# A change to a kernel

A Trainium2 kernel in Tile. Each change is traced through the code before it is run; then its result is given, and at the end why.

## The inputs

From the reference program:

~~~python
D_MODEL = 1024
BATCH = 1
SEQ = 512
DEPTH = 2
N_MIXERS = 2
CHUNK = 64
RMS_EPS = 1e-6
RWKV_HEAD = 64
RWKV_HEADS = D_MODEL // RWKV_HEAD
DECAY_LORA = max(32, int(round(1.8 * D_MODEL ** 0.5 / 32)) * 32)
A_LORA = max(32, int(round(1.8 * D_MODEL ** 0.5 / 32)) * 32)
GATE_LORA = max(32, int(round(0.6 * D_MODEL ** 0.8 / 32)) * 32)
GN_EPS = 64e-5
N_SHIFT_MIX = 6
SGU_BLOCK = 128
D_SGU = D_MODEL
SGU_GROUPS = 8
SGU_GROUP_DIM = D_SGU // SGU_GROUPS
LN_EPS = 1e-5
D_FF = -(-8 * D_MODEL // (3 * 256)) * 256
N_A = (DEPTH + 1) // N_MIXERS + (0 if N_MIXERS == 2 else 0)
N_B = DEPTH // N_MIXERS
kernel_name = "rwkv7_sgu_interleaved_sandwich_trunk"
_drawn_inputs = setup_inputs
def setup_inputs(seed: int = 0) -> dict:
    key = jax.random.key(seed)
    ks = jax.random.split(key, 32)
    D = D_MODEL
    nrm = lambda k, shape, scale: jax.random.normal(k, shape, jnp.float32) * scale
    return {
        "x": nrm(ks[0], (BATCH, SEQ, D), 1.0),
        "norm_gains": 1.0 + nrm(ks[1], (DEPTH, 4, D), 0.1),
        "rwkv_mix": jax.random.uniform(ks[2], (N_A, N_SHIFT_MIX, D), jnp.float32),
        "rwkv_w_rkv": nrm(ks[3], (N_A, 3, D, D), D ** -0.5),
        "rwkv_w0": jax.random.uniform(ks[4], (N_A, D), jnp.float32, -6.5, -1.5),
        "rwkv_w1": nrm(ks[5], (N_A, D, DECAY_LORA), D ** -0.5),
        "rwkv_w2": nrm(ks[6], (N_A, DECAY_LORA, D), 0.5 * DECAY_LORA ** -0.5),
        "rwkv_a0": nrm(ks[7], (N_A, D), 0.1),
        "rwkv_a1": nrm(ks[8], (N_A, D, A_LORA), D ** -0.5),
        "rwkv_a2": nrm(ks[9], (N_A, A_LORA, D), 0.5 * A_LORA ** -0.5),
        "rwkv_g1": nrm(ks[10], (N_A, D, GATE_LORA), D ** -0.5),
        "rwkv_g2": nrm(ks[11], (N_A, GATE_LORA, D), GATE_LORA ** -0.5),
        "rwkv_k_k": 0.85 + nrm(ks[12], (N_A, D), 0.05),
        "rwkv_k_a": 1.0 + nrm(ks[13], (N_A, D), 0.05),
        "rwkv_r_k": -0.04 + nrm(ks[14], (N_A, RWKV_HEADS, RWKV_HEAD), 0.02),
        "rwkv_gn_w": 1.0 + nrm(ks[15], (N_A, D), 0.1),
        "rwkv_gn_b": nrm(ks[16], (N_A, D), 0.02),
        "rwkv_w_o": nrm(ks[17], (N_A, D, D), D ** -0.5),
        "sgu_w_in": nrm(ks[18], (N_B, D, 2 * D_SGU), D ** -0.5),
        "sgu_b_in": nrm(ks[19], (N_B, 2 * D_SGU), 0.02),
        "sgu_ln_w": 1.0 + nrm(ks[20], (N_B, D_SGU), 0.1),
        "sgu_ln_b": nrm(ks[21], (N_B, D_SGU), 0.02),
        "sgu_ws": nrm(ks[22], (N_B, SGU_GROUPS, SGU_BLOCK, SGU_BLOCK), SGU_BLOCK ** -0.5),
        "sgu_bs": 1.0 + nrm(ks[23], (N_B, SGU_GROUPS, SGU_BLOCK), 0.1),
        "sgu_w_out": nrm(ks[24], (N_B, D_SGU, D), D_SGU ** -0.5),
        "ffn_w_gate": nrm(ks[25], (DEPTH, D, D_FF), D ** -0.5),
        "ffn_w_up": nrm(ks[26], (DEPTH, D, D_FF), D ** -0.5),
        "ffn_w_down": nrm(ks[27], (DEPTH, D_FF, D), D_FF ** -0.5),
    }
def setup_inputs(seed=0):
    import zlib
    import numpy as np
    out = dict(_drawn_inputs(seed))
    spreads = {}
    factors = {'rwkv_w1': 3.001,
     'rwkv_w2': 2.974,
     'rwkv_gn_b': 2.967,
     'sgu_b_in': 4.129,
     'sgu_ln_b': 7.808}
    for name, (base, spread) in spreads.items():
        noise = np.random.default_rng([zlib.crc32(name.encode()), seed]).standard_normal(out[name].shape)
        drawn = base * np.exp(spread * noise) if base else spread * noise
        out[name] = __import__('jax').numpy.asarray(drawn.astype(out[name].dtype))
    for name, factor in factors.items():
        out[name] = (out[name] * factor).astype(out[name].dtype)
    return out
~~~

## The kernel

This version passes the check below. Parts that the changes do not touch are left out, as marked.

~~~python
from contextlib import ExitStack
import concourse.bass as bass
import concourse.tile as tile
from concourse import mybir
from concourse.masks import make_identity
F32 = mybir.dt.float32
F32R = mybir.dt.float32r
I32 = mybir.dt.int32
AF = mybir.ActivationFunctionType
ALU = mybir.AluOpType
P = 128
T = 512
D = 1024
KT = D // P
TT = T // P
H2 = 8
C = 64
NC = T // C
DFF = 2816
NJ = DFF // P
RMS_EPS = 1e-6
GN_EPS = 64e-5
LN_EPS = 1e-5
LN_HALF = -0.6931471805599453
BANKS_RWKV = dict(pa=(0,), pl=(1, 2), pt=(3, 4), pb=(5, 6), pe=(0, 7, 3, 4), us=(0,), yp=(7,), mp=(5,), pf=(6,),
                  h0=(1, 3, 5, 7), h1=(2, 4, 0, 6), tr=(1, 2))
BANKS_F0 = dict(tr=(1, 2), gu=(3, 4, 7, 6), R=(3, 4), Q=(5, 0), Z=(7, 6), h0=(1, 2, 4, 0), h1=(3, 5, 7, 6))
BANKS_SGU = dict(tr=(1, 2), pa=(3, 5, 7, 6), h0=(1, 2, 4, 0), h1=(3, 5, 7, 6))
BANKS_F1 = dict(tr=(1, 2), gu=(4, 0, 7, 6), R=(4, 0), Q=(3, 5), Z=(7, 6), h0=(1, 2, 0, 5), h1=(4, 3, 7, 6))
SLOTS = 17
E2 = 7
PLAN = "P0 E0 P1 E1 P2 E2 P3 E3 X0 F0 B0 F1 V0 V1 V2 V3 B1 S0 F2 S1 F3 N0 B2 N1 B3 S2 N2 S3 N3".split()
XV = "xxxessss"
XSLOTS = 13
LAG = 2
PLAIN = (3, 2)
CROSS = (3, 3)
CROSS_ORDER = ("1p5p6p2p3p74", "1p5p6p2p3p74")
DECAY = 0.5 * 0.6065306597126334
class Norm:
    def __init__(self, trunk, col):
        self.k, self.col = trunk, col
        self.hT, self.xts, self.y = [], [], []
    def step(self, tt, xt):
        k, nc = self.k, self.k.nc
        if not self.hT:
            self.hT = [k.slot([P, 2, T], F32R, "hT") for _ in range(KT)]
        self.xts.append(xt)
        tok = slice(tt * P, (tt + 1) * P)
        gain = lambda kt: k.vec[self.col][:, kt:kt + 1]
        for srcs in k.rows_T(xt, lambda n: k.bank("tr", n)):
            for kt, src in srcs:
                nc.scalar.activation(self.hT[kt][:, 0, tok], src, AF.Copy, scale=gain(kt))
            for kt, src in srcs:
                nc.vector.scalar_tensor_tensor(self.hT[kt][:, 1, tok], src, gain(kt), self.hT[kt][:, 0, tok].bitcast(F32),
                                               op0=ALU.mult, op1=ALU.subtract)
    def finish(self):
        k = self.k
        junk = k.sm.tile([P, D], F32, name="hn", tag="hn", bufs=2)
        for xt in self.xts:
            s = [k.sumsq(xt[:, c:c + 512], junk[:, c:c + 512]) for c in (0, 512)]
            y = k.sm.tile([P, 1], F32, name="y2", tag="y2", bufs=8)
            self.y.append(k.rsqrt1(s[1], k.part(s[0], 1.0 / D, RMS_EPS), 1.0 / D, y))
    def row(self):
        k, nc = self.k, self.k.nc
        t = k.sm.tile([P, D], F32, name="hn", tag="hn", bufs=2)
        yb, dg = t[:, 0:T], t[:, T:2 * T]
        pt = k.bank("tr", "yb")
        for tt in range(TT):
            nc.gpsimd.tensor_scalar(dg[:, tt * P:(tt + 1) * P], k.ident, self.y[tt][:, 0:1], None, op0=ALU.mult)
        nc.tensor.matmul(pt, k.ones, dg, start=True, stop=True)
        nc.scalar.copy(yb, pt)
        return yb
class Quads:
    def __init__(self, trunk, norm, yb):
        self.k, self.norm, self.yb = trunk, norm, yb
        self.b = {}
    def split(self, name, src, tag="x"):
        k = self.k
        hi, lo = (k.slot([P, 4, 256], F32R, "bc", tag) for _ in range(2))
        k.split(hi, lo, src)
        self.b[name] = (hi, lo)
    def raw(self, j, l):
        k, v = self.k, self.k.nc.vector
        tok = slice(256 * l, 256 * l + 256)
        t = k.slot([P, 4, 256], F32, "braw", "x")
        for n in range(4):
            h = self.norm.hT[4 * j + n]
            v.tensor_tensor(t[:, n], h[:, 0, tok].bitcast(F32), h[:, 1, tok].bitcast(F32), op=ALU.add)
        v.tensor_tensor(t, t, self.yb[:, tok].unsqueeze(1).broadcast_to([P, 4, 256]), op=ALU.mult)
        return t
    def first(self):
        self.b11 = self.raw(0, 0)
        self.split(1, self.b11, "s")
        self.b21 = self.raw(1, 0)
        self.split(2, self.b21, "s")
    def second(self):
        k, v = self.k, self.k.nc.vector
        b11, b21, b12 = self.b11, self.b21, self.raw(0, 1)
        t1 = k.slot([P, 4, 256], F32, "tsum", "x")
        v.tensor_tensor(t1, b11, b12, op=ALU.subtract)
        self.split(5, t1, "s")
        b22 = self.raw(1, 1)
        v.tensor_tensor(b12, b22, b12, op=ALU.subtract)
# ... lines 105 to 110 left out
class Trunk:
    def __init__(self, ctx, tc, ins, out):
        self.ctx, self.tc, self.nc = ctx, tc, tc.nc
        self.i = ins
        self.out = out
        nc = tc.nc
        ep = ctx.enter_context
        self.const = ep(tc.tile_pool(name="const", bufs=1))
        self.wp = ep(tc.tile_pool(name="wp", bufs=2))
        self.xp = ep(tc.tile_pool(name="xp", bufs=TT))
        self.f0p = ep(tc.tile_pool(name="f0p", bufs=2))
        self.gp = ep(tc.tile_pool(name="gp", bufs=2))
        self.sm = ep(tc.tile_pool(name="sm", bufs=4))
        self.sp = ep(tc.tile_pool(name="sp", bufs=1))
        self.wx, self.nw = None, 0
        self.side = nc.vector
        self.ps = ep(tc.tile_pool(name="ps", bufs=1, space=bass.MemoryType.PSUM))
        self.tags, self.turn = BANKS_RWKV, {}
        self.ident = self.const.tile([P, P], F32, name="ident")
        make_identity(nc, self.ident)
        self.ones = self.const.tile([P, P], F32, name="ones")
        nc.gpsimd.memset(self.ones, 1.0)
        nc.scalar.activation(self.small("rr"), self.ones[:, 0:1], AF.Sqrt)
    def bank(self, tag, name):
        use = self.tags[tag]
        n = self.turn.get(use, 0)
        self.turn[use] = n + 1
        return self.ps.tile([P, 512], F32, name=name, tag=f"b{use[n % len(use)]}", bufs=1)
    def pa(self, name="pa"):
        return self.bank("pa", name)
    def pb(self, name="pb"):
        return self.bank("pb", name)
    def accs(self, half):
        return [self.bank("h1" if half else "h0", "acc") for _ in range(TT)]
    def slot(self, shape, dt, name, tag="s"):
        if tag == "x":
            return self.sx.tile(shape, dt, name=name, tag="x", bufs=XSLOTS)
        return self.sp.tile(shape, dt, name=name, tag="s", bufs=SLOTS)
    def split(self, hi, lo, src):
        self.nc.scalar.copy(hi, src)
        self.nc.vector.tensor_tensor(lo, src, hi.bitcast(F32), op=ALU.subtract)
    def weight(self, src, pool=False, spare=None):
        nc = self.nc
        shape = [P] + list(src.shape[1:])
        raw = self.wp.tile(shape, F32, name="wraw", tag="wraw", bufs=2)
        nc.sync.dma_start(out=raw, in_=src)
        self.nw += 1
        wp = self.wx if self.wx and self.nw % 2 else self.wp
        if spare:
            hi, lo = (spare(n, shape, F32R) for n in ("whi", "wlo"))
        else:
            hi = wp.tile(shape, F32R, name="whi", tag="whi", bufs=2)
            lo = wp.tile(shape, F32R, name="wlo", tag="wlo", bufs=2)
        if pool:
            nc.scalar.copy(hi, raw)
            nc.gpsimd.tensor_tensor(lo, raw, hi.bitcast(F32), op=ALU.subtract)
        else:
            self.split(hi, lo, raw)
        return hi, lo
    def mm3(self, out, lhs, rhs, start, stop, resumed=False):
        def mm(l, r, start, stop):
            self.nc.tensor.matmul(out, l, r, start=start, stop=stop, skip_group_check=resumed)
        mm(lhs[0], rhs[0], start, False)
        mm(lhs[0], rhs[1], False, False)
        mm(lhs[1], rhs[0], False, stop)
    def rsqrt(self, ss, n, scale, eps):
        nc, sm = self.nc, self.sm
        v = nc.vector
        a = sm.tile([P, n], F32, name="nr_a", tag="nr_a")
        v.tensor_scalar(a, ss, scale, eps, op0=ALU.mult, op1=ALU.add)
        h = sm.tile([P, n], I32, name="nr_h", tag="nr_h")
        v.tensor_scalar(h, a.bitcast(I32), 1, None, op0=ALU.arith_shift_right)
        y = sm.tile([P, n], F32, name="nr_y", tag="nr_y")
        v.tensor_scalar(y.bitcast(I32), h, -1.0, float(0x5F3759DF), op0=ALU.mult, op1=ALU.add)
        t = sm.tile([P, n], F32, name="nr_t", tag="nr_t")
# ... lines 186 to 190 left out
    def rsqrtn(self, ss, n, scale, eps):
        sm, v = self.sm, self.nc.vector
        c, r, m = (sm.tile([P, n], F32, name=t, tag=t) for t in ("nr_a", "nr_y", "nr_t"))
        v.tensor_scalar(c, ss, scale, eps, op0=ALU.mult, op1=ALU.add)
        self.nc.scalar.activation(r, c, AF.Sqrt)
        v.reciprocal(r, r)
        v.tensor_tensor(m, r, r, op=ALU.mult)
        v.scalar_tensor_tensor(m, m, -0.5, c, op0=ALU.mult, op1=ALU.mult)
        v.scalar_tensor_tensor(r, m, 1.5, r, op0=ALU.add, op1=ALU.mult)
        return r
    def bcast_row(self, row):
        t = self.gp.tile([P, D], F32, name="gain", tag="gain", bufs=2)
        self.nc.gpsimd.dma_start(out=t, in_=row.partition_broadcast(P))
        return t
    def small(self, name):
        return self.sm.tile([P, 1], F32, name=name, tag=name, bufs=6 if name in ("rc", "rh") else 4)
    def sumsq(self, src, junk):
        s = self.small("ss")
        self.nc.scalar.activation(junk, src, AF.Square, accum_out=s)
        return s
    def part(self, s, scale, eps):
        g = self.side
        c, h = self.small("rc"), self.small("rh")
        g.tensor_scalar(c, s, scale, eps, op0=ALU.mult, op1=ALU.add)
        g.tensor_scalar(h, s, -0.5 * scale, -0.5 * eps, op0=ALU.mult, op1=ALU.add)
        return c, h
    def rsqrt1(self, s, part, scale, y=None):
        nc, v = self.nc, self.nc.vector
        c, h = part
        r, m, t = (self.small(n) for n in ("rr", "rm", "rt"))
        y = self.small("ry") if y is None else y
        nc.scalar.activation(r, s, AF.Sqrt, scale=scale, bias=c[:, 0:1])
        self.side.tensor_scalar(m, s, -0.5 * scale, h[:, 0:1], op0=ALU.mult, op1=ALU.add)
        v.reciprocal(r, r)
        v.scalar_tensor_tensor(t, r, m[:, 0:1], r, op0=ALU.mult, op1=ALU.mult)
        v.scalar_tensor_tensor(y, t, 1.5, r, op0=ALU.add, op1=ALU.mult)
        return y
    def rows_T(self, xt, bank):
        for q in range(2):
            pt = bank("ptr")
            for j in range(4):
                kt = q * 4 + j
                self.nc.tensor.transpose(pt[:, j * P:(j + 1) * P], xt[:, kt * P:(kt + 1) * P], self.ident)
            yield [(q * 4 + j, pt[:, j * P:(j + 1) * P]) for j in range(4)]
    def prenorm(self, col):
        return Norm(self, col)
    def out_proj(self, acts, wrows, nk, row, xts, store=None, tail=3, norm=None, spare=None, mid=None, after=(), begun=None):
# ... lines 238 to 245 left out
        def mms(half, k, tt, w):
            tok = slice(tt * P, (tt + 1) * P)
            hi, lo = acts(k)
            self.mm3(accs[half][tt], (hi[:, tok], lo[:, tok]), w, k == 0, k == nk - 1, u0 > 0)
        def unit(half, u):
            own = spare if half and u < nu - late[1] else None
            with ExitStack() as order:
                for ins in after:
                    order.enter_context(self.tc.issue_after(ins.ins))
                hi, lo = self.weight(wrows(u)[:, :, cols[half]], spare=own)
            return [(2 * u + j, (hi[:, j, :], lo[:, j, :])) for j in range(2)]
        def first(half):
            if not u0:
                accs[half] = self.accs(half)
            for u in range(u0, nu - late[half]):
                for k, w in unit(half, u):
                    for tt in range(TT):
                        mms(half, k, tt, w)
        def post0(tt, junk):
            acc = accs[0][tt]
            s = self.sumsq(acc, junk)
            if tt % 2 == 0:
                f0.append(self.f0p.tile([P, 2, 512], F32, name="f0", tag="f0", bufs=2))
            v.tensor_tensor(f0[-1][:, tt % 2, :], acc, gain[:, cols[0]], op=ALU.mult)
            part.append(self.part(s, 1.0 / D, RMS_EPS))
            if not spare and tt == TT - 1:
                nc.scalar.activation(junk[:, 0:1], part[tt][0], AF.Sqrt)
        def post1(tt, hn):
            acc, lo, hi = accs[1][tt], hn[:, 0:512], hn[:, 512:1024]
            s = self.sumsq(acc, lo)
            v.tensor_tensor(hi, acc, gain[:, cols[1]], op=ALU.mult)
            y = self.rsqrt1(s, part[tt], 1.0 / D)
            for f, c in ((f0[tt // 2][:, tt % 2, :], cols[0]), (hi, cols[1])):
                v.scalar_tensor_tensor(xts[tt][:, c], f, y[:, 0:1], xts[tt][:, c], op0=ALU.mult, op1=ALU.add)
                if store is not None and tt == TT - 1:
                    nc.sync.dma_start(out=store[tt * P:(tt + 1) * P, c], in_=xts[tt][:, c])
            if store is not None and tt < TT - 1:
                nc.sync.dma_start(out=store[tt * P:(tt + 1) * P, :], in_=xts[tt])
        hn_tile = lambda: self.sm.tile([P, D], F32, name="hn", tag="hn", bufs=2)
# ... lines 285 to 293 left out
        for tt in range(TT):
            for half in range(2):
                for k, w in ends[half]:
                    mms(half, k, tt, w)
            if norm and tt >= LAG:
                norm.step(tt - LAG, xts[tt - LAG])
            hn = hn_tile()
# ... lines 301 to 307 left out
    def gate_up(self, li):
        return [self.i[n][li].rearrange("(kt p) n -> p kt n", p=P) for n in ("ffn_w_gate", "ffn_w_up")]
    def ffn(self, li, xts, norm, store=None, nxt=None, early=()):
# ... lines 311 to 320 left out
        def quad(n, j, f):
            pool, tag = ((self.wp, "wraw"), (self.f0p, "f0"), (self.gp, "gain"))[loads[0] % 3]
            loads[0] += 1
            t = pool.tile([P, 2, 4, P], F32, name="wq", tag=tag, bufs=2)
            for m, w in enumerate(wgu):
                load = nc.sync.dma_start(out=t[:, m], in_=w[:, 4 * j:4 * j + 4, (2 * n + f) * P:(2 * n + f + 1) * P])
                self.tc.keep_in_program_order(load)
            return t
        def product(ps, name, src, start=False):
            self.nw += 1
            wp = self.wx if self.nw % 2 else self.wp
            hi, lo = (wp.tile([P, 2, 4, P], F32R, name=t, tag=t, bufs=2) for t in ("whi", "wlo"))
            self.split(hi, lo, src)
            bh, bl = b[name]
            for m in range(2):
                for kt in range(4):
                    self.mm3(ps[:, 256 * m:256 * m + 256], (hi[:, m, kt], lo[:, m, kt]), (bh[:, kt], bl[:, kt]),
                             start and m == 0 and kt == 0, m == 1 and kt == 3, True)
        def wsum(x, y, out=None):
            s = self.slot([P, 2, 4, P], F32, "wsum", "x") if out is None else out
            v.tensor_tensor(s, x, y, op=ALU.add)
            return s
        def p1(n):
            o = pairs[n] = dict(act=self.slot([P, 2, T], F32, "act"))
            acts.append(o["act"])
            o["a11"] = quad(n, 0, 0)
            o["R"] = self.bank("R", "R")
            product(o["R"], 1, o["a11"], True)
            if len(seeded) < 2:
                q = self.bank("Q", "Q")
                seeded.append(q)
                bh = b[1][0]
                nc.tensor.matmul(q, bh[:, 0, 0:P], bh[:, 0:2].rearrange("p k t -> p (k t)"), start=True, stop=True)
            o["Q"] = seeded[(n - first) % 2]
            a.copy(o["Q"], o["R"])
        def gate(dst, src, sign=1.0):
            sg = self.fp.tile([P, 256], F32, name="sg", tag="sg", bufs=2)
            a.activation(sg, src[:, g], AF.Silu, scale=sign)
            if sign == 1.0:
                v.tensor_tensor(dst, sg, src[:, u], op=ALU.mult)
            else:
                v.scalar_tensor_tensor(dst, src[:, u], sign, sg, op0=ALU.mult, op1=ALU.mult)
        def p2(n):
            o = pairs[n]
            o["a12"] = quad(n, 1, 0)
            product(o["R"], 2, o["a12"])
            gate(o["act"][:, 0, g], o["R"])
        def p5(n):
            o = pairs[n]
            o["a21"], o["a22"] = quad(n, 0, 1), quad(n, 1, 1)
            o["s"] = wsum(o["a21"], o["a22"])
            o["Z"] = self.bank("Z", "Z")
            product(o["Z"], 5, o["s"], True)
            o["t"] = self.sm.tile([P, 2, T], F32, name="hn", tag="hn", bufs=2)
            a.copy(o["t"][:, 0], o["Z"])
        def p6(n):
            o = pairs[n]
            wsum(o["s"], o["a11"], o["s"])
            product(o["Q"], 6, o["s"])
            a.copy(o["t"][:, 1], o["Q"])
        def p7(n):
            o = pairs[n]
            product(o["Q"], 7, wsum(o["a11"], o["a21"]))
            o["cc"] = self.slot([P, 2, T], F32, "cc")
            v.scalar_tensor_tensor(o["cc"][:, 1], o["Q"], -1.0, o["t"][:, 0], op0=ALU.mult, op1=ALU.subtract)
        def p3(n):
            o = pairs[n]
            wsum(o["s"], o["a12"], o["s"])
            product(o["Z"], 3, o["s"])
            cc = o["cc"]
            v.tensor_tensor(cc[:, 0], o["Z"], o["t"][:, 1], op=ALU.add)
            a.activation(cc[:, :, g], cc[:, :, g], AF.Silu)
            v.tensor_tensor(o["act"][:, :, u], cc[:, :, g], cc[:, :, u], op=ALU.mult)
        def p4(n):
            o = pairs[n]
            product(o["Q"], 4, o["a22"])
            gate(o["act"][:, 1, g], o["Q"], -1.0)
        def plain(n, yb):
            act = self.slot([P, 2, T], F32, "act")
            acts.append(act)
            for f in range(2):
                j = 2 * n + f
                ws = early.pop(0) if early else [self.weight(w[:, :, j * P:(j + 1) * P]) for w in wgu]
                pp = [self.bank("gu", "gu") for _ in range(2)]
                for c in ((g, u) if j < 2 else (slice(0, 512),)):
                    for w, ps in zip(ws, pp):
                        for kt in range(KT):
                            self.mm3(ps[:, c], (w[0][:, kt, :], w[1][:, kt, :]), (hT[kt][:, 0, c], hT[kt][:, 1, c]),
                                     kt == 0, kt == KT - 1)
                yb = norm.row() if yb is None else yb
                t = act[:, f]
                v.tensor_tensor(t, pp[0], yb, op=ALU.mult)
                a.activation(t, t, AF.Silu)
# ... lines 414 to 432 left out
        def down(k):
            if k not in halves:
                t = halves[k] = self.slot([P, 2, T], F32R, "actw", "x" if k - 4 * s < XSLOTS - 3 * s else "s")
                self.split(t[:, 0], t[:, 1], acts[k // 2][:, k % 2])
            return halves[k][:, 0], halves[k][:, 1]
        def cross():
            accs = [self.accs(0), self.accs(1)]
            R, V, Z, Q = accs[0][0:2], accs[0][2:4], accs[1][0:2], accs[1][2:4]
            near = range(s)
            act = lambda n, tok: acts[n][:, :, tok]
            cols = (slice(0, 512), slice(512, 1024))
            sub = lambda o, x, y: v.tensor_tensor(o, x, y, op=ALU.subtract)
            sums = [self.slot([P, 2, 2, 256], F32, "asum", "x") for _ in near]
            ta, tb = ([self.slot([P, 2, 512], F32, "tsum", "x") for _ in near] for _ in range(2))
            t0, t1 = (self.sm.tile([P, 2, 512], F32, name="hn", tag="hn", bufs=2) for _ in range(2))
            rest = list(range(2 * s, NJ // 2))
            def load(n, half, t=None):
                if t is None:
                    pool, tag = ((self.wp, "wraw"), (self.f0p, "f0"))[loads[0] % 2]
                    loads[0] += 1
                    t = pool.tile([P, 2, 512], F32, name="wc", tag=tag, bufs=2)
                nc.sync.dma_start(out=t, in_=wd[n][:, :, cols[half]])
                return t
            def parts(w):
                self.nw += 1
                wp = self.wx if self.nw % 2 else self.wp
                hi, lo = (wp.tile([P, 2, 512], F32R, name=t, tag=t, bufs=2) for t in ("whi", "wlo"))
                self.split(hi, lo, w)
                return hi, lo
            def product(ps, left, right, start=False):
                for p in near:
                    x, w = left(p), right(p)
                    at = self.slot([P, 2, 2, 256], F32R, "ablk")
                    self.split(at[:, 0], at[:, 1], x)
                    hi, lo = parts(w)
                    for j in range(2):
                        for m in range(2):
                            tok = slice(m * P, (m + 1) * P)
                            self.mm3(ps[m], (at[:, 0, j, tok], at[:, 1, j, tok]), (hi[:, j], lo[:, j]),
                                     start and p == 0 and j == 0, p == s - 1 and j == 1, True)
            def straight():
                n = rest.pop(0)
                hi, lo = parts(load(n, 0))
                for j in range(2):
                    ah, al = down(2 * n + j)
                    for m, q in enumerate(R + V):
                        tok = slice(m * P, (m + 1) * P)
                        self.mm3(q, (ah[:, tok], al[:, tok]), (hi[:, j], lo[:, j]), m > 1 and n == 2 * s and j == 0,
                                 not rest and j == 1, True)
            def q1():
                def w(p):
                    t = load(p, 0)
                    load(p, 1, ta[p])
                    sub(tb[p], ta[p], t)
                    return t
                bh = b[1][0]
                for q in Q:
                    nc.tensor.matmul(q, bh[:, 0, 0:P], bh[:, 0:2].rearrange("p k t -> p (k t)"), start=True, stop=True)
                product(R, lambda p: act(p, g), w, True)
                for m in range(2):
                    a.copy(Q[m], R[m])
            def q5():
                def x(p):
                    v.tensor_tensor(sums[p][:, 0], act(p, u), act(s + p, u), op=ALU.add)
                    return sums[p][:, 0]
                product(Z, x, lambda p: tb[p], True)
                for m in range(2):
                    a.copy(t0[:, m], Z[m])
            def q6():
                def x(p):
                    sub(sums[p][:, 0], sums[p][:, 0], act(p, g))
                    return sums[p][:, 0]
                def w(p):
                    sub(tb[p], load(s + p, 1), tb[p])
                    return tb[p]
                product(Q, x, w)
                for m in range(2):
                    a.copy(t1[:, m], Q[m])
            def q2():
                def w(p):
                    t = load(s + p, 0)
                    sub(tb[p], t, tb[p])
                    return t
                product(R, lambda p: act(s + p, g), w)
            def q3():
                def x(p):
                    sub(sums[p][:, 0], act(s + p, g), sums[p][:, 0])
                    return sums[p][:, 0]
                def w(p):
                    t = load(s + p, 1)
                    sub(ta[p], t, ta[p])
                    return t
                product(Z, x, w)
                for m in range(2):
                    v.tensor_tensor(Z[m], Z[m], t1[:, m], op=ALU.add)
            def q7():
                def x(p):
                    sub(sums[p][:, 1], act(p, g), act(p, u))
                    return sums[p][:, 1]
                product(Q, x, lambda p: ta[p])
                for m in range(2):
                    a.copy(t1[:, m], Q[m])
                    v.tensor_tensor(Q[m], Q[m], t0[:, m], op=ALU.add)
                    v.tensor_tensor(V[m], V[m], t1[:, m], op=ALU.add)
            def q4():
                product(V, lambda p: act(s + p, u), lambda p: tb[p])
            steps = {"1": q1, "2": q2, "3": q3, "4": q4, "5": q5, "6": q6, "7": q7, "p": straight}
            for step in CROSS_ORDER[li]:
                steps[step]()
            return 2 * s, accs
        begun = cross() if s else None
        self.out_proj(down, lambda u: wd[u], NJ, gains[li, 3], xts, store, norm=nxt, begun=begun)
    def load_features(self):
# ... lines 546 to 553 left out
        for n, group in enumerate(groups):
            size = sum(cnt for _, _, cnt in group)
            rows = self.slot([P, D], F32, "frows")[0:size, 0:P]
            vecT = self.const.tile([P, size], F32, name=f"vecT{n}")
# ... lines 558 to 565 left out
        def turn(n):
            vecT, rows, size = turns[n]
            pt = self.bank("pl", "vt")
            nc.tensor.transpose(pt[:, 0:size], rows, self.ident[0:size, 0:size])
            nc.vector.tensor_copy(vecT, pt[:, 0:size])
        turn(0)
        self.features = lambda: turn(1)
    def rwkv(self, x0):
        nc, i, tc = self.nc, self.i, self.tc
        v, a, g = nc.vector, nc.scalar, nc.gpsimd
        mm = nc.tensor.matmul
        with ExitStack() as ctx:
            ep = ctx.enter_context
            rp = ep(tc.tile_pool(name="rp", bufs=1))
            dp = ep(tc.tile_pool(name="dp", bufs=1, space=bass.MemoryType.DRAM))
            Vd = dp.tile([T, D], F32, name="Vd")
            sa = [dp.tile([P, 2, NC, 2, C], F32, name="sa") for _ in range(4)]
            sb = [dp.tile([P, 2, NC, 2, C], F32, name="sb") for _ in range(4)]
            od = dp.tile([KT, P, T], F32, name="od")
            def e(name, shape=(P, T), dt=F32):
                return rp.tile(list(shape), dt, name=name, tag="e", bufs=2)
            def el(name, shape=(P, T), dt=F32):
                return rp.tile(list(shape), dt, name=name, tag="el", bufs=2)
            def e2(name, shape=(P, 2, T), dt=F32):
                return rp.tile(list(shape), dt, name=name, tag="e2", bufs=E2)
            def s4(name, shape, dt=F32):
                return self.slot(shape, dt, name)
            def xslot(name, shape, dt=F32):
                return self.xp.tile(shape, dt, name=name, tag="x", bufs=TT)
            def gslot(name, shape):
                return self.gp.tile(shape, F32, name=name, tag="gain", bufs=2)
            rmask = rp.tile([P, NC, C], mybir.dt.bfloat16, name="rmask")
            g.memset(rmask, 1.0)
            g.memset(rmask[:, :, 0:1], 0.0)
            bones = rp.tile([P, P], F32, name="bones")
# ... lines 601 to 603 left out
            lnh = rp.tile([P, 1], F32, name="lnh")
            g.memset(lnh, LN_HALF)
            tiny = rp.tile([P, 2], F32, name="tiny")
            g.memset(tiny[:, 0:1], -1e-24)
            g.memset(tiny[:, 1:2], 1e-24)
            hsel = rp.tile([P, 2], F32, name="hsel")
# ... lines 610 to 612 left out
            id32 = rp.tile([P, 32], F32, name="id32")
            g.memset(id32, 0.0)
            for r in range(0, P, 32):
                a.copy(id32[r:r + 32], self.ident[r:r + 32, r:r + 32])
            bd = lambda name, shape: rp.tile(shape, F32, name=name, tag="bd", bufs=1)
            w1 = s4("w1", [P, KT, 2, 64])
# ... lines 619 to 639 left out
            halfb = rp.tile([P, 2, KT], F32, name="halfb")
            v.tensor_scalar(halfb[:, 0, :], self.vec["rwkv_w0"], 0.5, None, op0=ALU.mult)
            v.tensor_scalar(halfb[:, 1, :], self.vec["rwkv_a0"], -0.5, None, op0=ALU.mult)
            hka = rp.tile([P, 2, KT], F32, name="hka")
            v.tensor_scalar(hka[:, 0, :], self.vec["rwkv_k_a"], -1.0, None, op0=ALU.mult)
            v.tensor_scalar(hka[:, 1, :], self.vec["rwkv_k_a"], -1.0, 2.0, op0=ALU.mult, op1=ALU.add)
            nkk = rp.tile([P, KT], F32, name="nkk")
# ... lines 647 to 649 left out
            omix = rp.tile([P, 48], F32, name="omix")
# ... lines 651 to 653 left out
            def mixed(c, kt):
                t = e("xs")
                a.activation(t, hk(kt), AF.Copy, scale=omixv(c, kt))
                v.scalar_tensor_tensor(t, hs(kt), mixv(c, kt), t, op0=ALU.mult, op1=ALU.add)
                return t
            def mixed_split(c, where):
                r = []
                for kt in range(KT):
                    t = mixed(c, kt)
                    new = dict(x=xslot, s=s4, e=e2)[where[kt]]
                    s = new("xsp", [P, 2, T], F32R)
                    self.split(s[:, 0, :], s[:, 1, :], t)
                    r.append(s)
                return r
# ... lines 668 to 676 left out
            for j, src in enumerate((hk, hs)):
                for kt in range(KT):
                    mm(acc, w1m[j][:, kt].rearrange("p j n -> p (j n)"), src(kt), start=j == 0 and kt == 0,
                       stop=j == 1 and kt == KT - 1)
            hf = el("hf")
            a.activation(hf[0:64], acc[0:64], AF.Tanh)
            v.tensor_copy(hf[64:128], acc[64:128])
            hid = rp.tile([P, 2, T], F32R, name="hid", tag="hid", bufs=1)
            self.split(hid[:, 0, :], hid[:, 1, :], hf)
            def feat_proj(w, xs, p):
                acc = self.bank("pl", "proj")
                hi, lo = self.weight(w.rearrange("(kt p) n -> p kt n", p=P)[:, :, p * P:(p + 1) * P])
                for kt in range(KT):
                    self.mm3(acc, (hi[:, kt, :], lo[:, kt, :]), (xs[kt][:, 0, :], xs[kt][:, 1, :]), kt == 0, kt == KT - 1)
                return acc
            def kr_proj(b):
                o = []
                for w, xs, n in ((wrkv[1], xk, "k"), (wrkv[0], xr, "r")):
                    t = e2(n)
                    for q in q2:
                        a.copy(t[:, q, :], feat_proj(w, xs, 2 * b + q))
                    o.append(t)
                return o
            sg = rp.tile([P, 2, T], F32R, name="sg")
            sgb = rp.tile([96, T], F32R, name="sgb")
            def g_hidden():
# ... lines 703 to 708 left out
                for kt in range(KT):
                    xg = mixed(5, kt)
                    xgs = s4("xgs", [P, 2, T], F32R)
                    self.split(xgs[:, 0, :], xgs[:, 1, :], xg)
                    self.mm3(accA, (g1h[:, kt, :], g1l[:, kt, :]), (xgs[:, 0, :], xgs[:, 1, :]), kt == 0, kt == KT - 1)
                    if kt:
                        mm(accB[0:32], g1s[:, kt, 0:32], xgs[:, 1, :], start=False, stop=False)
# ... lines 716 to 722 left out
                sb = el("sgbf")
                a.copy(sb[0:32], accB[32:64])
                v.tensor_tensor(sb[0:32], sb[0:32], accB[0:32], op=ALU.add)
                a.activation(sb[0:32], sb[0:32], AF.Tanh, scale=0.5)
                v.tensor_scalar(sb[0:32], sb[0:32], 0.5, 0.5, op0=ALU.mult, op1=ALU.add)
                a.copy(sgb[0:32], sb[0:32])
                a.copy(sgb[32:64], sb[0:32])
                v.tensor_tensor(sgb[64:96], sb[0:32], sgb[0:32].bitcast(F32), op=ALU.subtract)
            def v_proj(xs, qts):
                for qt in qts:
                    cols = slice(qt * 256, qt * 256 + 256)
                    acc = [self.pb("v") for _ in range(2)]
                    for u in range(2):
                        hi, lo = self.weight(wrkv[2].rearrange("(u j p) n -> u p j n", p=P, j=4)[u][:, :, cols])
                        for j in range(4):
                            kt = 4 * u + j
                            for tt in range(TT):
                                tok = slice(tt * P, (tt + 1) * P)
                                self.mm3(acc[tt // 2][:, (tt % 2) * 256:(tt % 2) * 256 + 256],
                                         (xs[kt][:, 0, tok], xs[kt][:, 1, tok]), (hi[:, j, :], lo[:, j, :]),
                                         kt == 0 and tt % 2 == 0, kt == KT - 1 and tt % 2 == 1)
                    for n in range(2):
                        t = e("vev")
                        a.copy(t, acc[n])
                        nc.sync.dma_start(out=Vd.rearrange("(n j p) f -> n p j f", p=P, j=2)[n][:, :, cols],
                                          in_=t.rearrange("p (j f) -> p j f", j=2))
            fv = lambda n, p: self.vec[n][:, p:p + 1]
            def small_split(name, src_fn, b):
                raw = rp.tile([P, 2 * P], F32, name=name, tag="ss_raw", bufs=1)
                src_fn(raw, slice(b * 2 * P, (b + 1) * 2 * P))
                hi = rp.tile([P, 2 * P], F32R, name=name + "h", tag="ss_hi", bufs=2)
                lo = rp.tile([P, 2 * P], F32R, name=name + "l", tag="ss_lo", bufs=2)
                self.split(hi, lo, raw)
                return hi, lo
            def load_wa2(raw, cs):
                nc.sync.dma_start(out=raw[0:64], in_=i["rwkv_w2"][0][:, cs])
                nc.sync.dma_start(out=raw[64:128], in_=i["rwkv_a2"][0][:, cs])
            def load_g2(raw, cs):
                nc.sync.dma_start(out=raw, in_=i["rwkv_g2"][0][0:P, cs])
# ... lines 762 to 764 left out
            def early(b, k, r):
                wh, wl = small_split("wa2", load_wa2, b)
                pc = rp.tile([P, 2, NC], F32, name="pc", tag="pc", bufs=4)
                pr = lambda q: 2 * b + q
                fcs = lambda q: slice(q * P, (q + 1) * P)
                if b % 2:
                    tws = bd("tws", [P, 2, 2, T])
                    tw, ta = tws[:, 0], tws[:, 1]
                    room = lambda name: self.sm.tile([P, 2, T], F32, name=name, tag="hn", bufs=2)
                else:
                    tw, ta = (self.f0p.tile([P, 2, T], F32, name=n, tag="f0", bufs=2) for n in ("tw", "ta"))
                    room = lambda name: gslot(name, [P, 2, T])
                for q in q2:
                    acc = self.bank("pe", "w")
                    self.mm3(acc, (wh[0:64, fcs(q)], wl[0:64, fcs(q)]), (hid[0:64, 0, :], hid[0:64, 1, :]), True, True)
                    a.activation(tw[:, q, :], acc, AF.Tanh, scale=0.5, bias=halfb[:, 0, pr(q):pr(q) + 1])
                for q in q2:
                    acc = self.bank("pe", "a")
                    self.mm3(acc, (wh[64:128, fcs(q)], wl[64:128, fcs(q)]), (hid[64:128, 0, :], hid[64:128, 1, :]), True, True)
                    a.activation(ta[:, q, :], acc, AF.Tanh, scale=-0.5, bias=halfb[:, 1, pr(q):pr(q) + 1])
                v.tensor_scalar(flat(tw), flat(tw), 1.0, None, op0=ALU.add)
# ... lines 786 to 801 left out
                for q in q2:
                    a.activation(ri[:, q, :], k[:, q, :], AF.Square, scale=fv("rwkv_k_k", pr(q)))
                    ssp = self.bank("pe", "ssp")
                    mm(ssp, bones, ri[:, q, :], start=True, stop=True)
                    a.activation(ri[:, q, :], ssp, AF.Relu, bias=tiny[:, 0:1])
                a.activation(flat(ri), flat(ri), AF.Ln, bias=tiny[:, 1:2])
# ... lines 808 to 823 left out
                BN = rp.tile([P, TT, 2, 2], F32, name="bn", tag="bn", bufs=4)
# ... lines 825 to 833 left out
            def upper(t, base):
                g.affine_select(out=t, in_=t, compare_op=ALU.is_ge, fill=0.0, base=base, pattern=[[0, 4], [1, C]],
                                channel_multiplier=-1)
            inv = []
            def front(b, o):
                MV, ST, BX = {}, {}, {}
# ... lines 840 to 849 left out
                LA = e2("LA", (P, 2, NC, C))
                Dm = self.f0p.tile([P, 2, 528], F32, name="Dm", tag="f0", bufs=2)
# ... lines 852 to 882 left out
            def back(b, o):
# ... lines 884 to 888 left out
                LX = e2("LX", (P, 2, 528))
# ... lines 890 to 898 left out
                for j in range(15):
                    n = 15 - j
                    tm = rp.tile([P, 2, 64], F32, name="tm", tag="tm", bufs=1)
# ... lines 902 to 905 left out
                Dt = rp.tile([P, 16, 2, 32], F32, name="Dt", tag="hid", bufs=1)
                Dn = self.sm.tile([P, 16, 2, 32], F32, name="hn", tag="hn", bufs=2)
# ... lines 908 to 973 left out
            def scan(b, o, then=None):
                MV, pc = o["MV"], o["pc"]
                Y = xslot("Y", [P, TT, 2, P])
                def new_su(c):
                    su = rp.tile([P, 2, 2, C], F32, name="su", tag="su", bufs=4)
                    vv = Vd[c * C:(c + 1) * C, 2 * b * P:2 * b * P + 2 * P].rearrange("t (q h v) -> t q h v", q=2, h=2)
                    for hd in range(2):
                        nc.sync.dma_start(out=su[64 * (1 - hd):64 * (1 - hd) + 64, :, hd, :], in_=vv[:, :, hd, :])
                        if c == 0:
                            g.memset(su[64 * hd:64 * hd + 64, :, hd, :], 0.0)
                    return su
# ... lines 985 to 1014 left out
            def group_norm(Y, tts):
# ... lines 1016 to 1019 left out
                mu = self.sm.tile([P, n4], F32, name="mu", tag="mu", bufs=2)
# ... lines 1021 to 1023 left out
                sq = self.sm.tile([P, n4, C], F32, name="hn", tag="hn", bufs=2)
                a.activation(sq.rearrange("p q v -> p (q v)"), yf, AF.Square)
                va = self.sm.tile([P, n4], F32, name="va", tag="va", bufs=2)
# ... lines 1027 to 1029 left out
            def bonus(b, o):
                fs = slice(b * 2 * P, (b + 1) * 2 * P)
                Vn = self.sm.tile([P, TT, 2, 2, C], F32, name="hn", tag="hn", bufs=2)
# ... lines 1033 to 1044 left out
            def gate_weights(b):
                fs = slice(b * 2 * P, (b + 1) * 2 * P)
                gh, gl = small_split("g2", load_g2, b)
                raw = rp.tile([96, 2 * P], F32, name="g2r", tag="ss_raw", bufs=1)
                for r in (0, 32, 64):
                    nc.sync.dma_start(out=raw[r:r + 32], in_=i["rwkv_g2"][0][P:160, fs])
                gx = rp.tile([96, 2 * P], F32R, name="g2x", tag="g2x", bufs=1)
                a.copy(gx, raw)
                v.tensor_tensor(gx[32:64], raw[32:64], gx[32:64].bitcast(F32), op=ALU.subtract)
                return gh, gl, gx
# ... lines 1055 to 1067 left out
            def finish(b, o, Y):
                tts = (0, 1, 2, 3)
                group_norm(Y, tts)
                w = gate_weights(b)
                for q, ob in enumerate(bonus(b, o)):
                    gated(b, Y, q, ob, w, tts)
                    nc.sync.dma_start(out=od[2 * b + q], in_=ob)
            OB, GW = [], []
            def finish_half(b, o, Y, tts):
                group_norm(Y, tts)
                for q, ob in enumerate(OB):
                    gated(b, Y, q, ob, GW[0], tts)
# ... lines 1080 to 1108 left out
            def acts(k):
                if k not in oT:
                    if k < 6 and k % 2 == 0:
                        oraw = s4("oraw", [P, 2, T])
                        nc.sync.dma_start(out=oraw, in_=od[k:k + 2].rearrange("q p t -> p q t"))
                        oT["raw"] = [oraw[:, 0, :], oraw[:, 1, :]]
                    oT[k] = s4("oT", [P, 2, T], F32R)
                    src = OB[k - 6] if k >= 6 else oT["raw"][k % 2]
                    for tok in (slice(0, 256), slice(256, 512)) if k >= 6 else (slice(0, 512),):
                        self.split(oT[k][:, 0, tok], oT[k][:, 1, tok], src[:, tok])
                return oT[k][:, 0, :], oT[k][:, 1, :]
            xts = [self.xp.tile([P, D], F32, name="x", tag="x", bufs=TT) for _ in range(TT)]
# ... lines 1121 to 1126 left out
    def sgu(self, xts, norm, nxt):
# ... lines 1128 to 1144 left out
        for half in range(2):
# ... lines 1146 to 1156 left out
            for tt in range(TT):
                v.scalar_tensor_tensor(vt[tt][:, hc], acc[tt], norm.y[tt][:, 0:1], bv[:, hc], op0=ALU.mult, op1=ALU.add)
                s = self.sm.tile([P, 1], F32, name="vs", tag="vs", bufs=8)
# ... lines 1160 to 1162 left out
        for tt in range(TT):
            mu = self.sm.tile([P, 2], F32, name="lmu", tag="lmu")
            v.tensor_tensor(mu[:, 0:1], sums[0][tt], sums[1][tt], op=ALU.add)
            v.tensor_scalar(mu[:, 1:2], mu[:, 0:1], -1.0 / D, None, op0=ALU.mult)
            junk = self.sm.tile([P, D], F32, name="hn", tag="hn", bufs=2)
# ... lines 1168 to 1184 left out
        for m in range(8):
# ... lines 1186 to 1188 left out
            t = self.sm.tile([P, T], F32, name="hn", tag="hn", bufs=2)
# ... lines 1190 to 1197 left out
        def early():
            for j in range(2):
                firsts.append([self.weight(w[:, :, j * P:(j + 1) * P], spare=lambda n, s, t: self.slot(s, t, n, "x"))
                               for w in self.gate_up(1)])
        self.out_proj(lambda k: (acts[k][:, 0, :], acts[k][:, 1, :]), lambda u: wo[u], KT, i["norm_gains"][1, 1], xts, tail=2, norm=nxt, mid=early)
        return firsts
def build(tc, ins, out):
    with ExitStack() as ctx:
        k = Trunk(ctx, tc, ins, out)
        nc = tc.nc
        xts = [k.xp.tile([P, D], F32, name="x", tag="x", bufs=TT) for t in range(TT)]
# ... lines 1209 to 1212 left out
        k.fp = ctx.enter_context(tc.tile_pool(name="fp", bufs=1))
        k.wx = ctx.enter_context(tc.tile_pool(name="wx", bufs=2))
        k.sx = ctx.enter_context(tc.tile_pool(name="sx", bufs=1))
# ... lines 1216 to 1223 left out
_INS = ["x", "norm_gains", "rwkv_mix", "rwkv_w_rkv", "rwkv_w0", "rwkv_w1", "rwkv_w2", "rwkv_a0", "rwkv_a1", "rwkv_a2",
# ... lines 1225 to 1227 left out
_OUTS = [((1, 512, 1024), "float32")]
def kernel(**inputs):
# ... lines 1230 to 1234 left out
    for name in _INS:
        arr = np.ascontiguousarray(inputs[name])
        arrays[f"in_{name}_dram"] = arr
        ins[name] = nc.dram_tensor(f"in_{name}_dram", arr.shape, mybir.dt.from_np(arr.dtype), kind="ExternalInput").ap()
    outs = [nc.dram_tensor(f"out_{n}_dram", shape, mybir.dt.from_np(np.dtype(dt)), kind="ExternalOutput").ap()
# ... lines 1240 to 1245 left out
~~~

## The check

Each version is built for the chip and then run in the instruction-level simulator with its race detector on. The run must end, and the outputs must be finite and agree with the reference within bounds. A version can fail by a data race, a semaphore race, a deadlock, NaN or inf, wrong values, a read of memory that it has not written, or a refusal by the build. The simulator fills memory that was never written with NaN and refuses most reads of bytes that still belong to an earlier tile. Tile gives a tile its slot at its first write; tiles of one tag take their slots in the order in which the code first writes them, while other ready work may be reordered; a deadlock over slots is found when the kernel is built.

## Change 1, to the kernel above

~~~diff
--- before.py
+++ after.py
@@ -35,7 +35,7 @@
 LAG = 2
 PLAIN = (3, 2)
 CROSS = (3, 3)
-CROSS_ORDER = ("1p5p6p2p3p74", "1p5p6p2p3p74")
+CROSS_ORDER = ("p1p5p6p2p374", "p1p5p6p2p374")
 DECAY = 0.5 * 0.6065306597126334
 class Norm:
     def __init__(self, trunk, col):
@@ -477,7 +477,7 @@
                     ah, al = down(2 * n + j)
                     for m, q in enumerate(R + V):
                         tok = slice(m * P, (m + 1) * P)
-                        self.mm3(q, (ah[:, tok], al[:, tok]), (hi[:, j], lo[:, j]), m > 1 and n == 2 * s and j == 0,
+                        self.mm3(q, (ah[:, tok], al[:, tok]), (hi[:, j], lo[:, j]), n == 2 * s and j == 0,
                                  not rest and j == 1, True)
             def q1():
                 def w(p):
@@ -485,12 +485,10 @@
                     load(p, 1, ta[p])
                     sub(tb[p], ta[p], t)
                     return t
-                bh = b[1][0]
-                for q in Q:
-                    nc.tensor.matmul(q, bh[:, 0, 0:P], bh[:, 0:2].rearrange("p k t -> p (k t)"), start=True, stop=True)
-                product(R, lambda p: act(p, g), w, True)
+                product(Q, lambda p: act(p, g), w, True)
                 for m in range(2):
-                    a.copy(Q[m], R[m])
+                    a.copy(t1[:, m], Q[m])
+                    v.tensor_tensor(R[m], R[m], t1[:, m], op=ALU.add)
             def q5():
                 def x(p):
                     v.tensor_tensor(sums[p][:, 0], act(p, u), act(s + p, u), op=ALU.add)
~~~

### Trace

1. The hunks in order.
   - `CROSS_ORDER` moves one `p` ahead of `1` and drops the `p` between `3` and `7`, for both layers.
   - `straight` sets start at `n == 2 * s and j == 0` for all four of `R + V`, where it was only for V (`m > 1`).
   - `q1` loses the two dummy matmuls on Q (and with them the read of `b[1][0]`). Its product goes to Q, Q is copied into `t1` (tag `hn`), and VectorE adds `t1` into R.

2. Count of `straight` calls. With s = 3, taken from `CROSS`, `rest` is `range(6, 11)`, five entries. The new string holds p before 1, 5, 6, 2 and 3: five. n runs 6, 7, 8, 9, 10, and `not rest` is true at n = 10. None is left over and none pops an empty list.

3. Is R opened before it is added to? The first `p` has n = 6. At j = 0 each of R0, R1, V0, V1 gets start on the first of its three matmuls. Each is a separate tag from `h0`, with 128 partitions × 512 fp32, so one full bank. The Trainium skill's PSUM page says that such a start clears the bank's bits and then sets those written, and all 512 columns are written. At j = 1 and afterwards start is False, so the products add. `q2` calls `product(R, ...)` without start and adds too.

4. Does the VectorE write into R survive? `v.tensor_tensor(R[m], R[m], t1[:, m], op=ALU.add)` has one PSUM input, one SBUF input and a 4-byte output, which is legal. That page says VectorE writes leave the bits alone; they are set from n = 6, so the matmuls of n = 7 accumulate onto the sum. Tile orders the PE matmuls of n = 6, the VectorE read and write, and the matmuls of n = 7, as accesses to one tile.

5. R is read while its `straight` sequence has not yet issued stop; is this a partial-sum fault? stop has no effect on the chip by the same page, which also allows a synchronised read in mid-group. Every `mm3` here passes True for `skip_group_check`. How a check on open groups treats a VectorE read is not printed; no printed line forbids it.

6. Without the seeding matmuls, are Q's bits set before `q6`? `product(Q, ..., w, True)` starts at p = 0, j = 0 for each m and covers both banks fully; p = 1 and 2 add. `q6` then adds with start False, and `q7` after it. Q holds the first product, as it did by the copy from R. R now holds straight(6) plus that product, and later the other four straights and `q2`. V and Z have unchanged terms, so the sums agree up to rounding.

7. `t1` now gets its slot in `q1`, ahead of `t0` in `q5`. `hn` has two slots; both tiles last to `q7`. Earlier `hn` tiles belong to pairs whose accesses precede `cross` in the program, so they can release. `q6` overwrites `t1` only after the VectorE add has read it, a tracked dependency. `q7` overwrites it after `q3` has read it.

8. Tag `x`: 3 `sums`, 3 `ta`, 3 `tb`, and `actw` for k - 12 < 4, so k = 12 to 15. The total is 13, equal to `XSLOTS`, whatever the order. The first `p` now takes two before `ta` and `tb`, and no tile must be freed by one of the thirteen.

9. Tag `s`, 17 slots: eleven `act` tiles at entry. n = 6 and 7 put halves in `x` and finish acts 6 and 7. At n = 8, acts 0–5 and 8–10 are nine, plus two halves: eleven, leaving six for `ablk`. At n = 10 there are acts 0–5, act 10 until its split, and six halves, thirteen in all. Room remains. `b[1]` is released earlier than before.

10. Loads: `straight` and `q1` both alternate `wraw` and `f0`, two slots each, and each is split before many more follow. `whi`/`wlo` alternate pools by `self.nw`. No consumer waits on a later load.

11. Order of the tail, `p374`: the last `p` completes V and R, `q3` reads Z and `t1`, `q7` adds into Q and V, and `q4` adds to V. V's bits are set since n = 6. The hand-over `return 2 * s, accs` is unchanged; the unseen part of `out_proj` receives the same tiles.

12. Forecast: no fault follows. The riskiest access is the VectorE add into open R, closed by start for every m at n = 6 and by Tile's ordering on that tile; the remaining doubt is an unprinted check on an open group.

Verdict before the run: it passes the check (chance of passing: 86 in 100).

### Result

The version passed the check. It also gave the right result on a Trainium2 chip.

## Why change 1 passed

A near version read memory that it had not written, or went out of bounds:

~~~text
RuntimeError: Attempt to read data for psum tensor acc_8087 (id: 317) accessed memory that's potentially conflicting with
  - yb_5779 (line 138, 
~~~

From that version to this one:

~~~diff
--- before.py
+++ after.py
@@ -478,5 +478,5 @@
                     for m, q in enumerate(R + V):
                         tok = slice(m * P, (m + 1) * P)
-                        self.mm3(q, (ah[:, tok], al[:, tok]), (hi[:, j], lo[:, j]), m > 1 and n == 2 * s and j == 0,
+                        self.mm3(q, (ah[:, tok], al[:, tok]), (hi[:, j], lo[:, j]), n == 2 * s and j == 0,
                                  not rest and j == 1, True)
             def q1():
@@ -486,10 +486,8 @@
                     sub(tb[p], ta[p], t)
                     return t
-                bh = b[1][0]
-                for q in Q:
-                    nc.tensor.matmul(q, bh[:, 0, 0:P], bh[:, 0:2].rearrange("p k t -> p (k t)"), start=True, stop=True)
-                product(R, lambda p: act(p, g), w, True)
+                product(Q, lambda p: act(p, g), w, True)
                 for m in range(2):
-                    a.copy(Q[m], R[m])
+                    a.copy(t1[:, m], Q[m])
+                    v.tensor_tensor(R[m], R[m], t1[:, m], op=ALU.add)
             def q5():
                 def x(p):
~~~

The weak place is R. With `p` ahead of `1`, `straight` at n = 6 makes the first access to the R tiles, so its first matmul must open their banks. The line `n == 2 * s and j == 0` does so for all four of `R + V`.

The near version already ran `p` first but kept `m > 1 and n == 2 * s and j == 0`. R[0] and R[1] then got a matmul without start, which reads what the bank holds. The message names that: a read for `acc_8087` conflicting with `yb_5779`, an earlier tile from `k.bank("tr", "yb")`; the `tr` banks (1, 2) are also in `h0`. That the `acc` tile is R[0] or R[1] is likely; the message does not say.

The Trainium skill's PSUM page gives the rule: without start a matmul adds where the bit is set. In the kernel before the change, `1` came first and `product(R, ..., w, True)` opened R.

The near version's later `product(R, ..., w, True)` would also have dropped the n = 6 sum (not run to that point). Here `q1` starts Q instead and adds through `t1` into R. VectorE writes leave the bits alone, so later matmuls accumulate.

The trace in hindsight. The forecast was right. Step 3 decided it: start now falls on R0 and R1 at n = 6, the access on which the near version stopped. Step 4 closes the VectorE add into R, and step 6 the removed seeding of Q. The counts hold: five `p` for n = 6 to 10, and 9 + 4 = 13 slots of tag `x`.

Step 11 is false in "the last `p` completes V and R": R is complete, but V still receives `q7`'s add and `q4`'s product, as the same step goes on to list.

The doubt in steps 5 and 12, a check on a VectorE access to an open group, is settled only for this kernel, where every `mm3` into R passes True for `skip_group_check`: build and simulator accepted it, and the chip gave the right result. Step 11's hand-over to `out_proj` rested on left-out lines.

To carry over. When a reordering changes which matmul first touches a PSUM accumulator, check that start moves to that matmul for every bank, and that the former first product no longer starts the same bank and drops the sum.
